# A change to a kernel

A Trainium2 kernel in raw Bass. Each change is traced through the code before it is run; then its result is given, and at the end why.

## The inputs

From the reference program:

~~~python
D_MODEL = 1024
BATCH = 1
SEQ = 1024
DEPTH = 1
CHUNK = 64
POOL_WIDTH = 1024
POOL_WINDOWS = (2, 4, 8, 16)
POOL_GROUPS = len(POOL_WINDOWS)
POOL_GROUP_WIDTH = POOL_WIDTH // POOL_GROUPS
HGRN_WIDTH = 1024
HGRN_EXPAND = 128
HGRN_HEADS = HGRN_WIDTH // HGRN_EXPAND
HGRN_HEAD_V = HGRN_WIDTH // HGRN_HEADS
MIX_WIDTH = POOL_WIDTH + HGRN_WIDTH
IN_WIDTH = 2 * POOL_WIDTH + 4 * HGRN_WIDTH
EPS = 1e-6
MIX_WIDTH_2 = D_MODEL
HEAD_DIM = 64
ATTN_WIDTH = MIX_WIDTH_2 // 2
ATTN_HEADS = ATTN_WIDTH // HEAD_DIM
SGU_WIDTH = MIX_WIDTH_2 - ATTN_WIDTH
SGU_GROUP_DIM = 64
SGU_GROUPS = SGU_WIDTH // SGU_GROUP_DIM
SGU_CHUNK = 128
DILATED_PATTERNS = ((128, 1), (512, 4), (2048, 16))
BLOCK_Q = 128
ROPE_THETA = 500000.0
ROT_DIM = HEAD_DIM // 4
ROT_HALF = ROT_DIM // 2
D_FF = ((8 * D_MODEL // 3 + 255) // 256) * 256
IN_PROJ_WIDTH = 3 * ATTN_WIDTH + 2 * SGU_WIDTH
RMS_EPS = 1e-6
LN_EPS = 1e-5
_drawn_inputs = setup_inputs
def setup_inputs(seed=0):
    out = dict(first_inputs(seed))
    for name, value in second_inputs(seed + 1).items():
        if name != "x":
            out[name + "_2"] = value
    return out
def setup_inputs(seed=0):
    import zlib
    import numpy as np
    out = dict(_drawn_inputs(seed))
    spreads = {}
    factors = {'ada_b': 3.178,
     'pool_scale': 12.975,
     'hgrn_norm_w': 10.055,
     'sgu_ln_gain_2': 6.401,
     'sgu_ln_bias_2': 35.819}
    for name, (base, spread) in spreads.items():
        noise = np.random.default_rng([zlib.crc32(name.encode()), seed]).standard_normal(out[name].shape)
        drawn = base * np.exp(spread * noise) if base else spread * noise
        out[name] = __import__('jax').numpy.asarray(drawn.astype(out[name].dtype))
    for name, factor in factors.items():
        out[name] = (out[name] * factor).astype(out[name].dtype)
    return out
~~~

## The kernel

This version passes the check below. Parts that the changes do not touch are left out, as marked.

~~~python
import math
from contextlib import ExitStack
import numpy as np
import concourse.bass as bass
import concourse.mybir as mybir
F32 = mybir.dt.float32
F32R = mybir.dt.float32r
I32 = mybir.dt.int32
ACT = mybir.ActivationFunctionType
ALU = mybir.AluOpType
AX = mybir.AxisListType
P = 128
D = 1024
S = 1024
KT = D // P
NT = S // P
HALF = 512
# ... lines 18 to 61 left out
OUT = {name: a + 1 for a, name in enumerate(("U2", "U3", "C22", "U4", "C21", "C11", "C12"))}
# ... lines 63 to 65 left out
BANK_OF = {name: b for b, name in enumerate(FIRST_PRODUCTS)}
# ... lines 67 to 70 left out
D_OP = {name: a for a, name in enumerate(DOWN)}
# ... lines 72 to 108 left out
Q_POS = {n: a for a, n in enumerate(Q_ORDER_A)}
# ... lines 110 to 132 left out
OT_MOVED, OT_FULL = 5, 2
T_ORDER = [4, 5, 6, 7, 0, 1, 2, 3]
PAIRS = [T_ORDER[2 * _r:2 * _r + 2] for _r in range(NT // 2)]
M_NORM, M_LN, M_SGU, M_ATT = (0, 1), 8, 9, 10
M_RES = [2, 11, 17]
T_BASE = [0, 2 * KT, 4 * KT, 5 * KT, 6 * KT]
T_END = 8 * KT
X_BANKS = 7
KEEP_WARM = 44
ACC_OPS = KT + 1
CHUNK_BUFS = 4
GATE_PARTS = 2 * KT + 2
def x_turn(half, k):
    return KT * (1 - half) + k
T_SLOTS = {2: [2, 3, 1]}
Q_ORDER = [4, 5, 6, 7, 0, 1, 2, 3]
Q_SLOT = {4: 0, 5: 1, 6: 0, 7: 1, 0: 0, 1: 1, 2: 0, 3: 1}
def program(nc, ap):
    ctx = ExitStack()
    with ctx:
        def sb(name, shape, dt=F32):
            return ctx.enter_context(nc.sbuf_tensor(name, shape, dt))
        def sem(name):
            return ctx.enter_context(nc.semaphore(name))
        h_hi = sb("h_hi", [P, KT, S], F32R)
        h_hi_at = nc.sbuf_base - KT * S * 4
        h_lo = sb("h_lo", [P, KT, S], F32R)
        h_lo_at = nc.sbuf_base - KT * S * 4
        w_raw = sb("w_raw", [P, RAW, 1024])
        w_raw_at = nc.sbuf_base - RAW * 1024 * 4
        w_hi = sb("w_hi", [P, 2, 1024], F32R)
        w_hi_at = nc.sbuf_base - 2 * 1024 * 4
        w_lo = sb("w_lo", [P, 2, 1024], F32R)
        w_lo_at = nc.sbuf_base - 2 * 1024 * 4
# ... lines 167 to 173 stand in the diff
        psum = ctx.enter_context(nc.psum_tensor("psum", [P, 8, HALF], F32))
        def rounded_pages(name, i, n):
            return nc.alloc_sbuf_tensor_at(name, [P, n * PAGE], F32R, offset=arena_at + i * PAGE * 4)
        t4_hi, t3_lo, t3_hi, t1_lo, t4_lo, t1_hi = [
            rounded_pages(name, i, 2).rearrange("p (k c) -> p k c", c=HALF)
            for name, i in (("t4_hi", 0), ("t3_lo", 4), ("t3_hi", 6), ("t1_lo", 8), ("t4_lo", 10), ("t1_hi", 12))]
        gw_more = rounded_pages("gw_more", 20, 3).rearrange("p (q e c) -> p q e c", e=2, c=HALF)
        def page(i, n=1):
            return arena[:, i * PAGE:(i + n) * PAGE]
        def tiles(i, n=NT):
            return page(i, n).rearrange("p (t c) -> p t c", c=PAGE)
        def two_banks(slot):
            return psum[:, 2 * slot:2 * slot + 2, :].rearrange("p b n -> p (b n)")
        def half_bank(n, half):
            return 0 if n == 1 and half == 0 else 4
        def col(name, i=0, n=1):
            return cols[:, VROW[name] + i:VROW[name] + i + n]
        silu_c = st[:, 0:8]
        c_col = silu_c
        mod = st[:, 8:24]
        mul_a = st[:, 24:32]
        lb = st[:, 32:40]
        one_lb = st[:, 40:48]
        lb_tmp = st[:, 48:56]
        ss = st[:, 56:72]
        ms = st[:, 72:80]
        rstd = st[:, 80:88]
        end_decay = st[:, 88:96]
        mean = st[:, 96:104]
        neg_max = st[:, 104:112]
        r_den = st[:, 112:120]
        pos = st[:, 120:128]
        sums = st[:, 128:136]
        ms_half0 = st[:, 136:144]
        ms_pair = [st[:, 144 + 4 * i:148 + 4 * i] for i in range(2)]
        rstd_pair = [st[:, 152 + 4 * i:156 + 4 * i] for i in range(2)]
        den_ = page(26)[:, 0:AH * NT]
        X0 = 0
        ADA = 8
        ACC = 26
        GATE_W = 25
        VECS, SQUARES = 20, 21
        WHOLE = [20, 21]
        FIRST_W = 22
        FIRST_RAW = 18
        GATE_ROW = 26
        NPOST = 25
        MIX = 0
        B_SIG, B_K, B_B, B_Q, B_QE, B_VT, B_V, B_KDT, B_KD, B_ATT = range(16, 26)
        B_SQ = 7
        B_S, B_D, B_K4, B_Q4 = 2, (3, 4, 5), 6, 1
        U_PAGES = [(16, 21), (17, 18)]
        S_A, S_B = 22, 24
        PW = [23, 19]
        RC = 20
        chunk_w = lambda c: page(ADA + 2 * (c % CHUNK_BUFS), 2).rearrange("p (k c) -> p k c", c=2 * P)
        chunk_acc = lambda c, e: page(ACC)[:, 2 * P * (2 * (c % 2) + e):2 * P * (2 * (c % 2) + e + 1)]
        first_ = rounded_pages("first_", FIRST_W, 4).rearrange("p (u e c) -> p u e c", e=2, c=PAGE)
# ... lines 232 to 237 stand in the diff
        mixp = [page(MIX + i) for i in range(16)]
        Y = tiles(16)
        XR = tiles(0)
        XO = tiles(8)
        o_c = {"C11": Y[:, 0:4, 0:HALF], "C12": Y[:, 0:4, HALF:], "C21": Y[:, 4:8, 0:HALF], "C22": Y[:, 4:8, HALF:]}
        o_raw = {"A11": [page(8 + j)[:, 0:HALF] for j in range(OJ)], "A21": [page(8 + j)[:, HALF:] for j in range(OJ)],
                 "A12": [page(j)[:, 0:HALF] for j in range(OJ)], "A22": [page(j)[:, HALF:] for j in range(OJ)]}
        spare = nc.alloc_sbuf_tensor_at("spare", [P, KT * S], F32, offset=h_hi_at).rearrange("p (k c) -> p k c", c=S)
        spare_lo = nc.alloc_sbuf_tensor_at("spare_lo", [P, KT * S], F32, offset=h_lo_at).rearrange("p (k c) -> p k c", c=S)
        o_raw["S3"] = [spare[:, j, 0:HALF] for j in range(OJ)]
        ob = {"B11": spare[:, :, HALF:], "B12": spare_lo[:, :, HALF:], "B22": spare_lo[:, :, 0:HALF], "B21": spare[:, :, 0:HALF]}
        ob.update({"T2": ob["B11"], "T4": ob["B11"], "T3": ob["B12"], "T1": ob["B12"]})
        O_A = {"P1": "A11", "P7": "S3", "P6": "A11", "P5": "A21", "P4": "A22", "P3": "A22", "P2": "A12"}
        oa_ring = nc.alloc_sbuf_tensor_at("oa_ring", [P, RAW * 1024], F32R, offset=w_raw_at).rearrange("p (s e c) -> p s e c", e=2, c=HALF)
        oa_last = rounded_pages("oa_last", 0, 8).rearrange("p (i e h c) -> p i e h c", e=2, h=2, c=HALF)
        def out_a(n):
            return [oa_ring[:, n % 4, e, :] if n < ON - 4 else oa_last[:, n % 4, e, 1, :] for e in range(2)]
        quarter = lambda x: x.rearrange("p a (b c) -> p (a b) c", c=HALF)
        q_tile = {"B11": quarter(w_raw[:, 0:2, :]), "B12": quarter(w_raw[:, 2:4, :]), "T2": page(0, 2).rearrange("p (j c) -> p j c", c=HALF), "T1": page(2, 2).rearrange("p (j c) -> p j c", c=HALF)}
        for name, at in (("B22", w_hi_at), ("B21", w_lo_at)):
            q_tile[name] = nc.alloc_sbuf_tensor_at("q_" + name, [P, 2048], F32, offset=at).rearrange("p (j c) -> p j c", c=HALF)
        Q_TILE = {"P1": "B11", "P7": "B12", "P6": "T2", "P5": "T1", "P4": "B11", "P3": "B22", "P2": "B21"}
        q_raw = {"A11": spare[:, 4:8, 0:HALF], "A21": spare[:, 4:8, HALF:], "A12": spare[:, 0:4, 0:HALF], "A22": spare[:, 0:4, HALF:],
                 "S3": page(20, 2).rearrange("p (j c) -> p j c", c=HALF)}
        qa_ring = rounded_pages("qa_ring", 8, 4).rearrange("p (s e c) -> p s e c", e=2, c=HALF)
        q_first = rounded_pages("q_first", 4, 4).rearrange("p (s e c) -> p s e c", e=2, c=HALF)
        qa_last = rounded_pages("qa_last", 12, 2).rearrange("p (s e c) -> p s e c", e=2, c=HALF)
        def q_a(n):
            if n in (24, 25):
                return [h_hi[:, 2 * n - 44 + e, HALF:] for e in range(2)]
            x = q_first[:, n] if n < QJ else qa_ring[:, n % 4] if n < QN - 2 else qa_last[:, n - (QN - 2)]
            return [x[:, e, :] for e in range(2)]
        def q_b2(n):
            return [h_lo[:, n % 8, e * HALF:(e + 1) * HALF] for e in range(2)]
# ... lines 272 to 301 left out
        as_raw = {name: halves(24, 2)[:, a, :] for a, name in enumerate(("S1", "S2", "S3", "S4"))}
# ... lines 303 to 318 left out
        plain_a21 = rounded_pages("plain_a21", 26, 1)
        plain_w = {"A11": w_slot("S2"), "A12": w_slot("S1"), "A22": w_slot("A22"), "A21": [plain_a21[:, 0:HALF], plain_a21[:, HALF:]]}
        s_raw = {name: page(14 + a // 2)[:, (a % 2) * HALF:(a % 2 + 1) * HALF] for a, name in enumerate(("S1", "S2", "S3", "S4"))}
# ... lines 322 to 353 left out
        sq_done, ln_done, rs_done, o1_done, o_done = (sem("sq_done"), sem("ln_done"), sem("rs_done"),
                                                      sem("o1_done"), sem("o_done"))
        pu_done, pgs_done, pg_done, win_step, pd_done, pm_full, pmix_done, pw_in, rc_in = (
            sem("pu_done"), sem("pgs_done"), sem("pg_done"), sem("win_step"), sem("pd_done"), sem("pm_full"),
            sem("pmix_done"), sem("pw_in"), sem("rc_in"))
# ... lines 359 to 410 left out
        def _(sp):
# ... lines 412 to 428 left out
            for s, c in enumerate((C_F, C_GH, C_V, C_Q)):
# ... lines 430 to 432 left out
            for s, c in enumerate((C_F, C_GH, C_V, C_Q)):
# ... lines 434 to 481 left out
            for i, g in enumerate(G_ORDER):
# ... lines 483 to 515 left out
            for b, blk in enumerate(IN2_BLOCKS):
# ... lines 517 to 639 left out
        def _(pool):
            unit_scale = ones[:].rearrange("p (a n) -> p a n", a=1).to_broadcast([P, KT, P])
            def split(u, s, landed, after, by_act=0):
# ... lines 643 to 645 left out
                if after is not None:
# ... lines 647 to 718 left out
            for a, s in enumerate(IN2_SLOTS):
# ... lines 720 to 782 left out
            for a, name in enumerate(("A11", "A21", "A12", "A22")):
# ... lines 784 to 815 left out
            def pair_lo(i, par):
                for q, name in enumerate(PRODUCTS):
# ... lines 818 to 828 left out
        def _(pe):
# ... lines 830 to 852 left out
            def transposes(n, src, order=range(KT), ready=None):
                ring = T_SLOTS[n]
                for a, k in enumerate(order):
                    if ready is not None and ready[a]:
# ... lines 857 to 859 left out
                    for t in range(NT):
                        o = two_banks(ring[a % len(ring)])[:, t * P:(t + 1) * P]
# ... lines 862 to 866 left out
            def transpose_half(n, half, ks, src=None):
                for k in ks:
# ... lines 869 to 871 left out
                    for a in range(4):
                        t = 4 * half + a
                        mm = pe.transpose(psum[:, half_bank(n, half) + k % 4, a * P:(a + 1) * P], (Y if src is None else src)[:, t, k * P:(k + 1) * P], ident[:])
# ... lines 875 to 896 left out
            def chunk_sums(c):
                pe.wait_ge(ada_acc, ACC_OPS * (c + 1))
                pe.wait_ge(mod_done, max(2 * c, 1))
                for a in range(2):
                    mm = pe.matmul(acc_mm[:, 2 * c + a:2 * c + a + 1], chunk_acc(c, 0)[:, a * P:(a + 1) * P], ones[:, 0:1], start=True, stop=True)
# ... lines 902 to 912 left out
            for _ in range(KEEP_WARM):
                pe.matmul(psum[:, X_BANKS, 0:P], ones[:], ones[:], start=True, stop=True)
# ... lines 915 to 928 left out
            def task_t0(h):
                pe.wait_ge(vt_done, h + 1)
                if not (type(h) is int and h == 0):
                    pe.wait_ge(ln_done, h)
                for i in range(NT):
                    mm = pe.transpose(blocks128(two_banks(2), i), blocks128(page(B_VT), i), ident[:])
                mm.then_inc(task_full, 1)
            def task_t1(h):
                pe.wait_ge(kdec_done, h + 1)
                if not (type(h) is int and h == 0):
                    pe.wait_ge(o1_done, h)
                for i in range(NT):
                    mm = pe.transpose(blocks128(two_banks(3), i), blocks128(page(B_KDT), i), ident[:])
                mm.then_inc(task_full, 1)
            def task_base(h):
                pe.wait_ge(v_done, h + 1)
                pe.wait_ge(kq4_done, 2 * h + 2)
                for i in range(NT):
                    mm = pe.matmul(blocks128(two_banks(2), i), blocks128(page(B_K4), i), blocks128(page(B_Q4), i), start=True, stop=True)
                mm.then_inc(task_full, 1)
            def task_span(h, j):
                if j < 2:
                    pe.wait_ge(kd_done, h + 1)
                else:
                    pe.wait_ge(pick_done, NL * h + (j - 1))
                pe.wait_ge(lvl_done, NL * h + j + 1)
                w = SPANS[j]
                for i in range(NT):
                    kq = blocks128(page(B_D[j % 3]), i)
                    late = kq.rearrange("p (n u w) -> p n u w", u=2, w=w)[:, :, 1, :]
                    rows = 64 if w == 64 else P
                    o = psum[0:rows, SPAN_BANK[j], 64 * i:64 * (i + 1)].rearrange("p (n w) -> p n w", w=w)
                    mm = pe.matmul(o, kq[:, 0:rows], late, start=True, stop=True)
                mm.then_inc(task_full, 1)
            def task_u(h):
                pe.wait_ge(base_done, h + 1)
                pe.wait_ge(kd_done, h + 1)
                for i in range(NT - 1):
                    mm = pe.matmul(blocks128(two_banks(2), i), blocks128(KD, i), blocks128(V, i), start=True, stop=True)
                mm.then_inc(task_full, 1)
            def task_o(h):
                pe.wait_ge(pick_done, NL * h + NL)
                pe.wait_ge(s_done, (NT - 1) * h + NT - 1)
                pe.wait_ge(qe_done, h + 1)
                for i in range(NT):
                    mm = pe.matmul(blocks128(two_banks(3), i), blocks128(V, i), blocks128(ATTN, i), start=True, stop=(i == 0))
                    if i:
# ... lines 976 to 984 stand in the diff
                z(0, 0)
                if not first:
                    task_o(h - 1)
                z(0, 1)
                if not first:
# ... lines 990 to 997 stand in the diff
                task_span(h, 1)
                task_u(h)
                z(2, 1)
                task_span(h, 2)
                z(3, 0)
                task_span(h, 3)
                z(3, 1)
                task_span(h, 4)
            for i in range(2 * KT - X_BANKS, 2 * KT):
                pe.wait_ge(*xt_taken(i))
            for k in range(KT):
                if k + 1 < KT:
                    chunk_sums(k + 1)
                if k < KT - 1:
                    pe.wait_ge(first_ready, 2 * k + 2)
                else:
                    ready(3)
                pe.wait_ge(hi_done, 2 * k + 2)
                pe.wait_ge(lo_done, 2 * k + 2)
                for u in range(3):
                    for half in range(2):
                        mm = first_k(u, half, k)
                    if k == KT - 1:
                        mm.then_inc(w_used, 1)
                first_k(3, 0, k)
            pe.wait_ge(mod_done, 2 * KT + 1)
            for k in range(KT):
                mm = first_k(3, 1, k)
            mm.then_inc(w_used, 1)
            def gate_rows():
                pe.wait_ge(gate_acc, GATE_PARTS)
                pe.wait_ge(pmix_done, 4)
                for n in range(2):
                    mm = pe.matmul(psum[:, 6 + n, :], ones[:], page(ACC)[:, n * HALF:(n + 1) * HALF], start=True, stop=True)
                mm.then_inc(mod_mm, 1)
            def z_half(it, j, half):
                if half == 0:
                    if type(it) is int and j == 1:
# ... lines 1036 to 1038 left out
                mm = fm_half(j % 2, two_banks(j % 2), half)
# ... lines 1040 to 1049 left out
            def pool_unit(g, j):
                pool_slot(g, j)
                z_unit(U_POOL + 4 * g + j, j, two_banks(j % 2))
# ... lines 1053 to 1070 left out
            def pool_half(j, half):
# ... lines 1072 to 1074 left out
                mm = fm_half(j % 2, two_banks(j % 2), half)
# ... lines 1076 to 1138 left out
            for a, j in enumerate(IN2_SLOTS):
# ... lines 1140 to 1145 left out
            def tm_block(u, js, on_last, free, order=range(NT)):
                for j in js:
                    pe.wait_ge(w_ready, u + (j + 1))
                    for kk in range(2):
                        k = 2 * j + kk
                        for a, t in enumerate(order):
                            if k == 0 and free is not None:
# ... lines 1153 to 1161 left out
            for g in range(SGU_G):
                mm = pe.transpose(blocks128(two_banks(0), g), blocks128(page(SPAT), g), ident[:])
# ... lines 1164 to 1168 left out
            def qk_pair(m):
# ... lines 1170 to 1173 left out
                for c0 in range(0, w, HALF):
                    c1 = min(c0 + HALF, w)
                    o = [two_banks(e)[:, c0:c1] for e in range(2)]
# ... lines 1177 to 1186 left out
            def p_t(n):
# ... lines 1188 to 1190 left out
                for j in range(n // AH + 1):
                    mm = pe.transpose(blocks128(two_banks(2), j), blocks128(probs[n % 4], j), ident[:])
# ... lines 1193 to 1209 left out
            def q_transpose(k):
                for t in range(NT):
                    mm = pe.transpose(blocks128(two_banks(Q_SLOT[k]), t), (att_o, u_b)[k // 4][:, t, (k % 4) * P:(k % 4 + 1) * P], ident[:])
# ... lines 1213 to 1357 left out
            for q, name in enumerate(SECOND_PRODUCTS):
# ... lines 1359 to 1375 left out
            def gu_pair(i):
                for q, name in enumerate(PRODUCTS):
# ... lines 1378 to 1418 left out
        def _(act):
# ... lines 1420 to 1437 left out
            A(lb_tmp, ones[:, 0:8], ACT.Sqrt)
# ... lines 1439 to 1441 left out
            def take_hi(n, mul=None, order=range(KT)):
                for a, k in enumerate(order):
                    act.wait_ge(tr_full, T_BASE[n] + a + 1)
                    src = two_banks(T_SLOTS[n][a % len(T_SLOTS[n])])
                    if mul is None:
# ... lines 1447 to 1454 left out
            def x_square(i, t):
# ... lines 1456 to 1458 left out
                A(page(SQUARES), tiles(X0)[:, t, :], ACT.Square, accum_out=ss[:, t:t + 1]).then_inc(ss_done, 2)
# ... lines 1460 to 1471 left out
            for i, t in enumerate((4, 5)):
                x_square(i, t)
            x_root(1)
            for i, t in enumerate((0, 1)):
# ... lines 1476 to 1501 left out
                    first_round(k + 2)
            act.wait_ge(lb_step, 1)
            A(lb_tmp, lb_tmp, ACT.Exp).then_inc(silu_done, 1)
            bB, qe, vt = page(B_B), page(B_QE), page(B_VT)
            def span_exp(h, j):
                act.wait_ge(d_done, NL * h + j + 1)
                A(page(B_D[j % 3]), page(B_D[j % 3]), ACT.Exp).then_inc(e_done, 1)
            def base_exp(h):
                act.wait_ge(d4_done, h + 1)
                A(page(B_K4), page(B_Q4), ACT.Exp, scale=-1.0).then_inc(e4_done, 1)
                A(page(B_Q4), page(B_Q4), ACT.Exp).then_inc(e4_done, 1)
            def front(it, z0):
                act.wait_ge(w_used, z0 + 1)
                if not (type(it) is int and it == 0):
                    act.wait_ge(fc_done, it)
                A(page(B_SIG), two_banks(0), ACT.Sigmoid).then_inc(sig_done, 1)
            def gate_sig(it):
                act.wait_ge(w_used, 4 * it + 2)
                A(mix_slot(it), two_banks(1), ACT.Sigmoid).then_inc(gsig_done, 1)
            def log_f(it):
                act.wait_ge(fc_done, it + 1)
                A(bB, bB, ACT.Ln).then_inc(lf_done, 1)
            def decays(it):
                act.wait_ge(b_done, it + 1)
                A(end_decay, bB.rearrange("p (c t) -> p c t", t=P)[:, :, P - 1], ACT.Exp).then_inc(end_done, 1)
                act.wait_ge(dk_done, it + 1)
                A(page(B_KDT), page(B_KDT), ACT.Exp).then_inc(ek_done, 1)
            def take_q(it, z0, slot=1):
                act.wait_ge(w_used, z0 + 4)
                if not (type(it) is int and it == 0):
                    act.wait_ge(lvl_done, NL * it)
                copy(page(B_Q), two_banks(slot)).then_inc(q_done, 1)
            def take_v(it, z0, slot=0):
                act.wait_ge(w_used, z0 + 3)
# ... lines 1536 to 1554 stand in the diff
                A(page(B_SQ), two_banks(2), ACT.Ln, scale=1.0 / P, bias=EPS).then_inc(ln_done, 1)
                act.wait_ge(ln_done, h + 1)
                A(page(B_SQ), page(B_SQ), ACT.Exp, scale=-0.5).then_inc(rs_done, 1)
            def mix_slot(it):
                return arena[:, bass.ds((MIX + 8 + it) * PAGE, PAGE)]
            front(0, 0)
            gate_sig(0)
            take_v(0, 0, 2)
            log_f(0)
            take_q(0, 0, 3)
            decays(0)
            def step(it):
                h = it - 1
                begin(h)
# ... lines 1569 to 1576 stand in the diff
                take_v(it, 4 * it)
                log_f(it)
                take_q(it, 4 * it)
                decays(it)
            step(1)
            with act.Fori(2, HEADS) as it:
                step(it)
            def pool_in(g, j):
                act.wait_ge(w_used, U_POOL + 4 * g + j + 1)
                if j % 2 == 0:
                    if g >= 2:
                        act.wait_ge(pm_full, 2 * (g - 2) + 2)
                    copy(page(U_PAGES[g % 2][j // 2]), two_banks(0)).then_inc(pu_done, 1)
                else:
                    A(mixp[2 * G_ORDER[g] + j // 2], two_banks(1), ACT.Sigmoid).then_inc(pgs_done, 1)
            h = HEADS - 1
            begin(h)
# ... lines 1594 to 1603 stand in the diff
            pool_in(0, 2)
            act.wait_ge(task_full, TASKS * h + TASK_BASE)
            pool_in(0, 3)
            o_squares(h)
            act.dma_start(page(PW[1]).rearrange("p (g c d) -> p g c d", g=2, c=2),
                          ap["pool_w"][0, 2:4].rearrange("g (c p) d -> p g c d", p=P)).then_inc(pw_in, 16)
            act.dma_start(page(RC)[:, 0:64], ap["k_inv_count"]).then_inc(rc_in, 16)
            pool_in(1, 0)
            o_norm(h)
            for j in range(1, 4):
                pool_in(1, j)
            for g in range(2, GROUPS):
                for j in range(4):
                    pool_in(g, j)
            def take_p1(i, par):
                act.wait_ge(gp_done, NPR * i + 1)
                copy(p1_of[par], psum[:, BANK_OF["A11"], :]).then_inc(p1_done, 2 if type(i) is int and i == 1 else 1)
            def take_b11(mul, ks):
                for k in ks:
                    act.wait_ge(tr_full, T_BASE[4] + k + 1)
                    src = psum[:, 4 + k % 4, :]
                    A(x_hi[("B11", "B21")[k // 4]][:, k % 4, :], src, ACT.Identity, scale=mul(k)).then_inc(hi_done, 1)
            def out_hi(n, name, j):
                if n >= 4:
                    act.wait_ge(o_step, n - 3)
                if name == "P4" and j == 0:
                    act.wait_ge(pmix_done, 8)
                x = {"P7": "S3", "P6": "S2", "P5": "S1", "P3": "S4"}.get(name)
                if x is not None:
                    act.wait_ge(o_ssum, O_BASE + O_POOL[x] + j + 1)
                copy(out_a(n)[0], o_raw[O_A[name]][j]).then_inc(o_hi, 1)
                act.wait_ge(*landed_b(O_TILE[name], j))
                copy(out_b(n)[0], ob[O_TILE[name]][:, j, :]).then_inc(o_hi, 1)
            def out_square(name, t, i, col_, e=0):
                act.wait_ge(o_sums, (O_BASE, Q_C0)[e] + O_C[name] + (2 * t + 1 if name == "C22" else t + 1))
                if e or i:
                    act.wait_ge(ysq_done, 16 * e + i)
                A(page((24, 25)[e])[:, 0:HALF], o_c[name][:, t, :], ACT.Square, accum_out=ss[:, col_:col_ + 1]).then_inc(ysq_done, 1)
# ... lines 1642 to 1649 left out
            def out_x(pair, e=0):
                x = (XO, XR)[e]
                for a, t in enumerate(PAIRS[pair]):
                    act.wait_ge(res_done, NT * e + 2 * pair + a + 1)
                    act.wait_ge(ss_done, (NT, 32)[e] + 2 * pair + a)
                    A(page(25), x[:, t, :], ACT.Square, accum_out=ss[:, t:t + 1]).then_inc(ss_done, 1)
# ... lines 1656 to 1722 left out
            def gelu(b, dst, kw):
                for a, t in enumerate(T_ORDER):
# ... lines 1725 to 1731 left out
            for t in range(NT):
                if t:
                    act.wait_ge(var_done, 4 + t)
                A(JUNK3, vs_b[:, t, :], ACT.Square, bias=mean[:, t:t + 1], accum_out=ss[:, t:t + 1]).then_inc(var_done, 1)
# ... lines 1736 to 1738 left out
            copy(page(SPAT_T), two_banks(0)).then_inc(spat_tr, 1)
            take_hi(2)
            N = AH * NT
            def pt_copy(n):
# ... lines 1743 to 1746 left out
                copy(probs_t[n % 3][:, 0:w], two_banks(2)[:, 0:w]).then_inc(pt_done, 1)
            def mix_square(x, i, t, col_):
                act.wait_ge(ss_done, 16 + i)
                A(JUNK3, x[:, t, :], ACT.Square, accum_out=ss[:, col_:col_ + 1]).then_inc(ss_done, 1)
            def q_raw_copy(k):
                act.wait_ge(tr_full, T_BASE[3] + Q_ORDER.index(k) + 1)
                A(spare[:, k, :], two_banks(Q_SLOT[k]), ACT.Identity, scale=cols[:, VROW["attn_out_norm_2"] + k:VROW["attn_out_norm_2"] + k + 1]).then_inc(hi_done, 2)
            def q_hi_a(n, name, j):
# ... lines 1755 to 1759 left out
                if x is not None:
# ... lines 1761 to 1766 left out
            def q_hi_b(n, name, j):
# ... lines 1768 to 1770 left out
                if x is not None:
# ... lines 1772 to 1775 left out
            for n in range(N + 2):
# ... lines 1777 to 1796 left out
                if n == N - 1:
                    A(lb_tmp, ones[:, 0:8], ACT.Sqrt)
# ... lines 1799 to 1833 left out
            def q_x(t):
                i = T_ORDER.index(t)
                act.wait_ge(res_done, NT + i + 1)
                A(Y[:, t, :], XR[:, t, :], ACT.Square, accum_out=ss[:, t:t + 1]).then_inc(ss_done, 1)
                act.dma_start(x_mid[1][t], XR[:, t, :]).then_inc(spilled_a if i < 4 else spilled_b if t < 2 else spilled[1], 16)
            def q_square(t):
                act.wait_ge(o_sums, Q_C0 + Q_C11[t])
                act.wait_ge(ysq_done, 24 + 2 * t)
                A(page(25), Y[:, t, :], ACT.Square, accum_out=ss[:, NT + t:NT + t + 1]).then_inc(ysq_done, 2)
# ... lines 1843 to 1895 left out
            def b_taken(k):
                act.wait_ge(tr_full, T_BASE[4] + KT + 2 * k + 2)
                for e, name in enumerate(("B12", "B22")):
# ... lines 1899 to 1901 left out
            def t_hi(k):
                for a, (name, raw) in enumerate((("T1", r11), ("T3", r22), ("T2", t2_raw))):
# ... lines 1904 to 1950 left out
            def gu_pair(i, par, order, then, settled, ahead=False):
                for q, name in enumerate(order):
# ... lines 1953 to 1976 left out
            def square(y, t, col_, ready, i):
                act.wait_ge(sums_out, OUT0 + ready)
                act.wait_ge(ysq_done, 32 + i)
                A(h_lo[:, 7, 0:HALF], y[:, t, :], ACT.Square, accum_out=ss[:, col_:col_ + 1]).then_inc(ysq_done, 1)
# ... lines 1981 to 1983 left out
            for n in range(4, DN):
                round_a(n)
                round_b(n)
                if n == DJ:
                    A(lb_tmp, ones[:, 0:8], ACT.Sqrt)
# ... lines 1989 to 2004 left out
        def _(dve):
# ... lines 2006 to 2015 left out
            def take_lo(n, mul=None, order=range(KT)):
                for a, k in enumerate(order):
                    dve.wait_ge(hi_done, T_BASE[n] + a + 1)
                    src = two_banks(T_SLOTS[n][a % len(T_SLOTS[n])])
                    hi = h_hi[:, k, :].bitcast(F32)
                    if mul is None:
# ... lines 2022 to 2030 left out
            dve.memset(ones[:], 1.0).then_inc(ones_set, 1)
# ... lines 2032 to 2086 left out
            for i, t in enumerate((6, 7)):
# ... lines 2088 to 2092 left out
            for i, t in enumerate((2, 3)):
# ... lines 2094 to 2118 left out
            def gate_g(it):
                dve.wait_ge(gsig_done, it + 1)
                m = arena[:, bass.ds((MIX + 8 + it) * PAGE, PAGE)]
                TT(m, m, two_banks(1), ALU.mult).then_inc(g_done, 1)
            def gate_f(it):
                dve.wait_ge(sig_done, it + 1)
                dve.wait_ge(lb_step, 5)
                i = it
                TS(sig, sig, one_lb[:, bass.ds(i, 1)], lb[:, bass.ds(i, 1)], ALU.mult, ALU.add).then_inc(f_done, 1)
                dve.wait_ge(f_done, it + 1)
                TS(kk_, sig, -1.0, 1.0, ALU.mult, ALU.add).then_inc(k_done, 1)
                TS(bb, sig, F_MIN, None, ALU.max).then_inc(fc_done, 1)
            def decay_sums(it):
                dve.wait_ge(lf_done, it + 1)
                for c in range(NT):
                    x = dve.tensor_tensor_scan(b_chunks[:, c, :], ones[:], b_chunks[:, c, :], 0.0, ALU.mult, ALU.add)
                x.then_inc(b_done, 1)
            def decayed_keys(it):
                dve.wait_ge(b_done, it + 1)
                kdt = page(B_KDT)
                TT(kdt.rearrange("p (c t) -> p c t", t=P), b_chunks[:, :, P - 1:P].to_broadcast([P, NT, P]), b_chunks, ALU.subtract).then_inc(dk_done, 1)
                dve.wait_ge(ek_done, it + 1)
                TT(kdt, kdt, kk_, ALU.mult).then_inc(kdec_done, 1)
            def halves(x, w):
                return x.rearrange("p (n u w) -> p n u w", u=2, w=w)
            def span_d(h, j):
                w = SPANS[j]
                d, b4 = halves(page(B_D[j % 3]), w), halves(bb, w)
                ref = b4[:, :, 0, w - 1:w].to_broadcast([P, S // (2 * w), w])
                if j >= 3:
                    dve.wait_ge(task_full, TASKS * h + SPAN_TASK[j - 3])
                TT(d[:, :, 1, :], b4[:, :, 1, :], ref, ALU.subtract)
                TT(d[:, :, 0, :], ref, b4[:, :, 0, :], ALU.subtract).then_inc(d_done, 1)
            def base_d(h):
                x, b4 = page(B_Q4), bb.rearrange("p (n w) -> p n w", w=BASE)
                TT(page(B_K4)[:, 0:S // BASE], b4[:, :, 0], b4[:, :, BASE - 1], ALU.add).then_inc(d4_ref, 1)
# ... lines 2155 to 2163 stand in the diff
                e, k4, q4 = halves(page(B_D[j % 3]), w), halves(kk_, w), halves(qq, w)
                dve.wait_ge(e_done, NL * h + j + 1)
                TT(e[:, :, 0, :], e[:, :, 0, :], k4[:, :, 0, :], ALU.mult)
                TT(e[:, :, 1, :], e[:, :, 1, :], q4[:, :, 1, :], ALU.mult).then_inc(lvl_done, 1)
            att3 = page(B_ATT).rearrange("p (i t) -> p i t", t=P)
            base_mask = lvl_mask[:, 0:P].rearrange("p (a t) -> p a t", a=1).to_broadcast([P, NT, P])
            def base_pick(h):
                dve.wait_ge(const_in, 32)
                dve.wait_ge(att_zero, 1)
                dve.wait_ge(task_full, TASKS * h + TASK_BASE)
                dve.copy_predicated(att3, base_mask, two_banks(2).rearrange("p (i t) -> p i t", t=P)).then_inc(base_done, 1)
            def pick(h, j, at):
                w = SPANS[j]
                dve.wait_ge(const_in, 32)
                dve.wait_ge(task_full, at[j][0])
                dve.wait_ge(pick_done if j else base_done, at[j][1])
                nb = P // (2 * w)
                data = psum[:, SPAN_BANK[j], :]
                m = lvl_mask[:, P + 64 * j:P + 64 * (j + 1)]
                if w == 64:
                    to = page(B_ATT).rearrange("p (n u w) -> p n u w", u=2, w=w)[0:64, :, 1, :]
                    dve.tensor_copy(to, data[0:64].rearrange("p (n w) -> p n w", w=w)).then_inc(pick_done, 1)
                else:
                    to = page(B_ATT).rearrange("p (i n u w) -> p i n u w", i=NT, u=2, w=w)[:, :, :, 1, :]
                    data = data.rearrange("p (i n w) -> p i n w", i=NT, w=w)
                    m = m.rearrange("p (a n w) -> p a n w", a=1, w=w).to_broadcast([P, NT, nb, w])
                    dve.copy_predicated(to, m, data).then_inc(pick_done, 1)
            def states(h):
                dve.wait_ge(task_full, TASKS * h + TASK_U)
                dve.wait_ge(end_done, h + 1)
                sst = page(B_S)
                for c in range(NT - 1):
                    u = two_banks(2)[:, c * P:(c + 1) * P]
                    if c == 0:
                        dve.tensor_copy(sst[:, 0:P], u).then_inc(s_done, 1)
# ... lines 2199 to 2211 stand in the diff
                if not (type(h) is int and h == 0):
                    back_3(h - 1)
                span_kq(h, 1)
                span_d(h, 2)
                base_pick(h)
                span_kq(h, 2)
                pick(h, 0, at)
                span_d(h, 3)
                gate()
                pick(h, 1, at)
                span_d(h, 4)
                states(h)
                span_kq(h, 3)
                span_kq(h, 4)
                pick(h, 2, at)
                f()
                pick(h, 3, at)
                pick(h, 4, at)
            def back_3(h):
                dve.wait_ge(rs_done, h + 1)
                t1 = page(B_SQ)
                STT(t1, two_banks(3), col("hgrn_norm_w"), t1, ALU.mult, ALU.mult).then_inc(o1_done, 1)
                dve.wait_ge(o1_done, h + 1)
                dve.wait_ge(g_done, h + 1)
                m = arena[:, bass.ds((MIX + 8 + h) * PAGE, PAGE)]
                TT(m, m, t1, ALU.mult).then_inc(o_done, 1)
            gate_f(0)
            gate_g(0)
            decay_sums(0)
            decayed_keys(0)
            dve.memset(page(B_ATT), 0.0).then_inc(att_zero, 1)
            def step(it):
                def next_f():
                    gate_f(it)
# ... lines 2246 to 2250 left out
            def pool_gate(g, j):
                dve.wait_ge(pgs_done, 2 * g + j + 1)
                m = mixp[2 * G_ORDER[g] + j]
                TT(m, m, two_banks(1), ALU.mult).then_inc(pg_done, 1)
# ... lines 2255 to 2265 left out
                    dve.tensor_copy(dst[:, 0:w], src[:, 0:w]).then_inc(win_step, 1)
                    steps[0] += 1
                    wstep(TT(dst[:, w:S], src[:, w:S], src[:, 0:S - w], ALU.add))
                    src, w = dst, 2 * w
                dve.wait_ge(rc_in, 16)
                wstep(TT(src[:, 0:w], src[:, 0:w], page(RC)[:, 16 * G_ORDER[g]:16 * G_ORDER[g] + w], ALU.mult))
                TT(u[:, 0:w], src[:, 0:w], u[:, 0:w], ALU.subtract).then_inc(win_step, 1)
                steps[0] += 1
                STT(u[:, w:S], src[:, w:S], 1.0 / w, u[:, w:S], ALU.mult, ALU.subtract).then_inc(pd_done, 1)
                dve.wait_ge(pd_done, 2 * g + c + 1)
            def pool_out(g):
                for dt in range(2):
                    dve.wait_ge(pm_full, 2 * g + dt + 1)
                    dve.wait_ge(pg_done, 2 * g + dt + 1)
                    m = mixp[2 * G_ORDER[g] + dt]
                    STT(m, two_banks(2 + dt), col("pool_scale", 2 * G_ORDER[g] + dt), m, ALU.mult, ALU.mult).then_inc(pmix_done, 1)
            def gate_sum(m):
                k, h = m // 2, m % 2
                acc = page(ACC)[:, h * HALF:(h + 1) * HALF]
                dve.wait_ge(gate_in[h], 16 * (k + 1))
                if k:
                    dve.wait_ge(gate_acc, m - 1)
                if k == 0:
                    TS(acc, gate_part[h], silu_c[:, 0:1], None, ALU.mult).then_inc(gate_acc, 1)
                elif k < KT:
                    STT(acc, gate_part[h], silu_c[:, k:k + 1], acc, ALU.mult, ALU.add).then_inc(gate_acc, 1)
                else:
                    TT(acc[0:1, :], acc[0:1, :], gate_part[h][0:1, :], ALU.add).then_inc(gate_acc, 1)
            def gate_rows():
                dve.wait_ge(mod_mm, KT + 2)
                dve.wait_ge(row_in, 32)
                TT(gate_row, two_banks(3), page(NPOST), ALU.mult).then_inc(mod_done, 1)
            gate_sums = {(1, 1): range(0, 5), (2, 0): range(5, 10), (2, 1): range(10, 14), (3, 0): range(14, 18)}
            h = HEADS - 1
# ... lines 2300 to 2305 stand in the diff
            for g in range(1, GROUPS):
                for c in range(2):
                    window(g, c)
                    if g > 1 or c:
                        pool_gate(g, c)
                    for m in gate_sums.get((g, c), ()):
                        gate_sum(m)
                if g == GROUPS - 1:
                    gate_rows()
                pool_out(g - 1)
            def take_b11(mul, ks):
                for k in ks:
                    name = ("B11", "B21")[k // 4]
                    dve.wait_ge(hi_done, T_BASE[4] + k + 1)
                    STT(x_lo[name][:, k % 4, :], psum[:, 4 + k % 4, :], mul(k), x_hi[name][:, k % 4, :].bitcast(F32),
                        ALU.mult, ALU.subtract).then_inc(lo_done, 1)
            def out_lo(n, name, j):
                dve.wait_ge(o_hi, 2 * n + 1)
                hi, lo = out_a(n)
                TT(lo, o_raw[O_A[name]][j], hi.bitcast(F32), ALU.subtract).then_inc(oa_lo, 1)
            def product_sum(p, t):
                bank = psum[:, 4 * (p % 2) + t, :]
                c11_, c12_, c21_, c22_ = [o_c[x][:, t, :] for x in ("C11", "C12", "C21", "C22")]
                dve.wait_ge(o_step, (p + 1) * OJ if p < NPR - 1 else ON - O_TAIL + t + 1)
                if p == 1:
                    dve.wait_ge(o_p1, O_BASE + t + 1)
                    TT(c21_, bank, c11_, ALU.add).then_inc(o_sums, 1)
                elif p == 2:
                    TT(c12_, bank, c11_, ALU.add).then_inc(o_sums, 1)
                elif p == 3:
                    dve.wait_ge(o_sums, O_BASE + O_C["U3"] + t + 1)
                    TT(c22_, bank, c21_, ALU.add).then_inc(o_sums, 1)
                    TT(c12_, bank, c12_, ALU.add).then_inc(o_sums, 1)
                elif p == 4:
# ... lines 2340 to 2356 left out
            def out_ms(r, y, x, e=0):
                m = ms_pair[r % 2]
                if y is not None:
# ... lines 2360 to 2363 left out
                if x is not None:
# ... lines 2365 to 2368 left out
            def out_rstd(r, y, x, e=0):
                m, rs, X = ms_pair[r % 2], rstd_pair[r % 2], (XO, XR)[e]
                dve.wait_ge(sqrt_done, M_RES[e] + r + 1)
                cs = slice(0 if y is not None else 2, 4 if x is not None else 2)
                dve.reciprocal(rs[:, cs], m[:, cs]).then_inc(rstd_done, 1)
                dve.wait_ge(rstd_done, M_RES[e] + r + 1)
                if x is not None:
                    t = PAIRS[x][0]
                    TS(Y[:, t, :], X[:, t, :], rs[:, 2:3], None, ALU.mult).then_inc(xn_done, 1)
                if y is not None:
                    for a, t in enumerate(PAIRS[y]):
# ... lines 2380 to 2491 left out
            def in2_copy(b, dst, scale):
                if b == 0:
                    dve.wait_ge(spilled[0], 16 * NT)
                for a, t in enumerate(T_ORDER):
# ... lines 2496 to 2499 left out
                    if scale is None:
# ... lines 2501 to 2544 left out
            def q_raw_copy(k):
                dve.wait_ge(tr_full, T_BASE[3] + Q_ORDER.index(k) + 1)
                TS(spare[:, k, :], two_banks(Q_SLOT[k]), cols[:, VROW["attn_out_norm_2"] + k:VROW["attn_out_norm_2"] + k + 1], None, ALU.mult).then_inc(lo_done, 2)
# ... lines 2548 to 2554 left out
            def pt_copy(n):
# ... lines 2556 to 2559 left out
                dve.tensor_copy(probs_t[n % 3][:, 0:w], two_banks(2)[:, 0:w]).then_inc(pt_done, 1)
            for n in range(AH * NT):
# ... lines 2562 to 2566 left out
                dve.tensor_tensor_reduce(probs[n % 4][:, 0:w], two_banks(n % 2)[:, 0:w], BIAS[:, PAGE - w:PAGE], -1.0, F_BIG,
# ... lines 2568 to 2759 left out
            def sum_next(i, par, name):
# ... lines 2761 to 2768 left out
                order = SECOND_PRODUCTS if type(i) is int and i == 1 else PRODUCTS
# ... lines 2770 to 2965 left out
def constants():
# ... lines 2967 to 2969 left out
    for j, w in enumerate(SPANS):
# ... lines 2971 to 2978 left out
    return {
        "k_ident": np.eye(P, dtype=np.float32),
        "k_level_mask": mask,
        "k_tril": np.tril(np.ones((P, P), np.float32)),
# ... lines 2983 to 3004 left out
~~~

## The check

Each version is built for the chip and then run in the instruction-level simulator with its race detector on. The run must end, and the outputs must be finite and agree with the reference within bounds. A version can fail by a data race, a semaphore race, a deadlock, NaN or inf, wrong values, a read of memory that it has not written, or a refusal by the build. The simulator fills memory that was never written with NaN and refuses most reads of bytes that still belong to an earlier tile.

## Change 1, to the kernel above

~~~diff
--- before.py
+++ after.py
@@ -167,7 +167,8 @@
         arena = sb("arena", [P, 27 * PAGE])
         arena_at = nc.sbuf_base - 27 * PAGE * 4
         ident = sb("ident", [P, P])
-        ones = sb("ones", [P, P])
+        ones_r = sb("ones_r", [P, P], F32R)
+        ones = ones_r[:].bitcast(F32)
         cols = sb("cols", [P, VROWS])
         lvl_mask = sb("lvl_mask", [P, P + NL * 64], I32)
         st = sb("st", [P, 160])
@@ -232,6 +233,7 @@
         first_hi, first_lo = [first_[:, :, e, :] for e in range(2)]
         first_raw = page(FIRST_RAW, 2).rearrange("p (u c) -> p u c", c=PAGE)
         first_raw_k = lambda s: (first_raw if s < 2 else w_raw)[:, s, :].rearrange("p (k c) -> p k c", c=P)
+        sq_hi, sq_lo = [rounded_pages(name, i, 1)[:] for name, i in (("sq_hi", B_D[2]), ("sq_lo", B_SQ))]
         gate_part = [page(GATE_W)[:, h * HALF:(h + 1) * HALF] for h in range(2)]
         acc_mm = psum[:, X_BANKS, P:P + 2 * KT]
         gate_row = page(GATE_ROW)
@@ -976,9 +978,10 @@
                         mm = pe.matmul(blocks128(two_banks(3), i), blocks128(SST, i - 1), blocks128(page(B_QE), i), start=False, stop=True)
                 mm.then_inc(task_full, 1)
             def task_ms(h):
-                pe.wait_ge(sq_done, h + 1)
-                for half in range(2):
-                    mm = pe.matmul(psum[:, 4 + half, :], ones[:], page(B_SQ)[:, half * HALF:(half + 1) * HALF], start=True, stop=True)
+                for e, sq in enumerate((sq_hi, sq_lo)):
+                    pe.wait_ge(sq_done, 3 * h + (2 + e))
+                    for half in range(2):
+                        mm = pe.matmul(psum[:, 4 + half, :], ones_r[:], sq[:, half * HALF:(half + 1) * HALF], start=(e == 0), stop=(e == 1))
                 mm.then_inc(task_full, 1)
             def head(h, z):
                 first = type(h) is int and h == 0
@@ -990,8 +993,8 @@
                     task_ms(h - 1)
                 z(1, 0)
                 task_t0(h)
+                z(1, 1)
                 task_t1(h)
-                z(1, 1)
                 task_base(h)
                 task_span(h, 0)
                 z(2, 0)
@@ -1536,19 +1539,21 @@
                 copy(vt, two_banks(slot)).then_inc(vt_done, 1)
             def begin(h):
                 base_exp(h)
+                if not (type(h) is int and h == 0):
+                    o_squares(h - 1)
                 span_exp(h, 0)
                 span_exp(h, 1)
-                if not (type(h) is int and h == 0):
-                    o_squares(h - 1)
                 act.wait_ge(b_done, h + 1)
                 A(qe, bB, ACT.Exp).then_inc(eb_done, 1)
-            def take_vk(h):
+            def take_vt(h):
                 act.wait_ge(task_full, TASKS * h + 1)
                 copy(page(B_V), two_banks(2)).then_inc(v_done, 1)
+            def take_kd(h):
                 act.wait_ge(task_full, TASKS * h + 2)
                 copy(page(B_KD), two_banks(3)).then_inc(kd_done, 1)
             def o_squares(h):
                 act.wait_ge(task_full, TASKS * h + TASK_O)
+                A(sq_hi, two_banks(3), ACT.Square).then_inc(sq_done, 1)
                 A(page(B_SQ), two_banks(3), ACT.Square).then_inc(sq_done, 1)
             def o_norm(h):
                 act.wait_ge(task_full, TASKS * h + TASK_MS)
@@ -1569,8 +1574,9 @@
                 front(it, 4 * it)
                 if not (type(it) is int and it == 1):
                     o_norm(h - 1)
-                take_vk(h)
+                take_vt(h)
                 span_exp(h, 2)
+                take_kd(h)
                 gate_sig(it)
                 span_exp(h, 3)
                 span_exp(h, 4)
@@ -1594,10 +1600,11 @@
             act.wait_ge(fc_done, HEADS)
             pool_in(0, 0)
             o_norm(h - 1)
-            take_vk(h)
+            take_vt(h)
+            span_exp(h, 2)
+            take_kd(h)
             act.dma_start(page(PW[0]).rearrange("p (g c d) -> p g c d", g=2, c=2),
                           ap["pool_w"][0, 0:2].rearrange("g (c p) d -> p g c d", p=P)).then_inc(pw_in, 16)
-            span_exp(h, 2)
             pool_in(0, 1)
             span_exp(h, 3)
             span_exp(h, 4)
@@ -2155,9 +2162,10 @@
                 dve.wait_ge(d4_ref, h + 1)
                 ref = page(B_K4)[:, 0:S // BASE].rearrange("p (n a) -> p n a", a=1).to_broadcast([P, S // BASE, BASE])
                 STT(x.rearrange("p (n w) -> p n w", w=BASE), ref, -0.5, b4, ALU.mult, ALU.add).then_inc(d4_done, 1)
-            def base_kq(h):
+            def base_k(h):
                 dve.wait_ge(e4_done, 2 * h + 2)
                 TT(page(B_K4), page(B_K4), kk_, ALU.mult).then_inc(kq4_done, 1)
+            def base_q(h):
                 TT(page(B_Q4), page(B_Q4), qq, ALU.mult).then_inc(kq4_done, 1)
             def span_kq(h, j):
                 w = SPANS[j]
@@ -2199,13 +2207,19 @@
                     else:
                         dve.wait_ge(s_done, (NT - 1) * h + c)
                         STT(sst[:, c * P:(c + 1) * P], sst[:, (c - 1) * P:c * P], end_decay[:, c:c + 1], u, ALU.mult, ALU.add).then_inc(s_done, 1)
+            def squares_lo(h):
+                dve.wait_ge(sq_done, 3 * h + 2)
+                TT(sq_lo, page(B_SQ), sq_hi.bitcast(F32), ALU.subtract).then_inc(sq_done, 1)
             def spans(h, gate, f):
                 at = [(TASKS * h + SPAN_TASK[j], NL * h + j if j else h + 1) for j in range(NL)]
                 base_d(h)
                 span_d(h, 0)
                 span_d(h, 1)
                 dve.wait_ge(q_done, h + 1)
-                base_kq(h)
+                base_k(h)
+                if not (type(h) is int and h == 0):
+                    squares_lo(h - 1)
+                base_q(h)
                 span_kq(h, 0)
                 dve.wait_ge(eb_done, h + 1)
                 TT(qe, qe, qq, ALU.mult).then_inc(qe_done, 1)
@@ -2300,6 +2314,7 @@
             spans(h, lambda: pool_gate(0, 0), lambda: pool_gate(0, 1))
             dve.wait_ge(task_full, TASKS * h + TASK_O)
             window(0, 0)
+            squares_lo(h)
             window(0, 1)
             back_3(h)
             pool_gate(1, 0)
~~~

### Trace

1. The hunks, in order.
 - `ones` becomes `ones_r` (F32R, [P, P], 512 B per partition as before) plus an F32 bitcast view.
 - `sq_hi` is an F32R name on page `B_D[2]` = 5, and `sq_lo` on page `B_SQ` = 7.
 - `task_ms` runs four F32R matmuls into banks 4 and 5, with waits on `sq_done` at 3h+2 and 3h+3.
 - `head` issues `z(1, 1)` before `task_t1`.
 - `begin` puts `o_squares(h - 1)` before the two `span_exp` calls.
 - `take_vk` splits into `take_vt` and `take_kd`, with `span_exp(h, 2)` between them, in the loop and in the tail.
 - `o_squares` gains a Square into `sq_hi`.
 - `base_kq` splits, with `squares_lo(h - 1)` in between.
 - The tail gets `squares_lo(h)` between the two windows of group 0.

2. Counts on `sq_done`. Head 0: ScalarE increments to 1 and 2, `squares_lo(0)` waits for 3·0+2 = 2 and makes it 3. PE waits for 2, then 3. Head 3: ScalarE gives 10 and 11, VectorE waits for 11 and gives 12, PE waits for 11 and 12. Head 7: 22, 23, then 24. Could ScalarE's first increment for head h arrive before VectorE's for h-1 and satisfy a wait wrongly? `o_squares(h)` waits for `task_full` at `TASK_O` of h. PE issues that task after `task_ms(h - 1)`, which waited for 3h. The increments are therefore ordered.

3. Page 5, before the `sq_hi` write. Its earlier user is span 2 of the same head: `span_d`, `span_exp`, `span_kq`, then PE's `task_span(h, 2)`. `o_squares(h)` waits for `task_o(h)`. Matmuls complete in program order, as the Trainium skill says in its TensorE page, so span 2 has been read. Spans 3 and 4 use `B_D[j % 3]`, pages 3 and 4.

4. Page 5, after the write. The next writer is `span_d(h, 2)`, which has no wait of its own at j = 2. Can it overwrite squares PE still reads? In `spans(h)` it follows `back_3(h - 1)`, whose `dve.wait_ge(rs_done, h + 1)` with h-1 needs `o_norm(h - 1)`. That waits for `TASK_MS`, incremented by the last of the four matmuls. The overwrite waits for that chain.

5. Page 7. `o_squares(h-1)` writes fp32 squares there; the previous user is `back_3(h - 2)`, ahead of VectorE's picks of head h-1, and `task_o(h-1)` waits for those picks. `squares_lo` then reads page 7 and `sq_hi` after both Squares (the wait covers both) and writes page 7 in place at the same elements. The Ln in `o_norm` writes page 7 only after `TASK_MS`, so after PE has read `sq_lo`.

6. PSUM. With `start=(e == 0)` the order is bank 4 start, bank 5 start, bank 4 add, bank 5 add. No PE work stands between them and each bank holds one open group, so the second start clears only bank 5. The result is sum(hi)+sum(lo). `task_t0(h)` still waits for `ln_done` before reusing banks 4 and 5. Both Squares read banks 6 and 7, and `task_t1(h)` waits for `o1_done`, after `back_3` has read them.

7. Values. `sq_hi` is the square rounded on write and `sq_lo` the rounded remainder from an identical fp32 Square of the same PSUM, so the split loses little; ones are exact at 1.0. This follows the hi/lo form used by `take_hi` and `take_lo`.

8. Deadlock around the loop, head h = 3. ScalarE: `base_exp(3)`, `o_squares(2)`, spans 0 and 1, `eb_done`. `o_squares(2)` needs `task_o(2)`, which needs the picks, states and qe of head 2; all are earlier on VectorE than `spans(3)`. VectorE: `base_k(3)` needs `e4_done` 8, issued before `o_squares(2)`. `squares_lo(2)` needs 8 on `sq_done`. `base_q` then brings `kq4_done` to 8, the value `task_base(3)` wants. `q_done` comes from the previous ScalarE step. No edge leads back.

9. `span_exp(h, 2)` before `take_kd`. It needs `d_done` at NL·h+3, from `span_d(h, 2)`. That comes after `back_3(h - 1)` (needs `o_norm(h-1)`, earlier on ScalarE) and `span_kq(h, 1)` (needs `e_done` NL·h+2, from `begin`). Does anything before it need `kd_done`? Only PE's spans and `task_u` do, and VectorE first waits for those tasks in `base_pick`, after `span_d(h, 2)`. For h = 0, `back_3` is skipped. The cycle does not form.

10. `z(1, 1)` moved up. It writes the second half of `two_banks(1)`, bank 3; `z(1, 0)` runs before it and handles the slot wait in omitted lines. `task_t1` writes banks 6 and 7. The increments of `task_full` keep the order t0, t1, base. `gate_sig` reads the pair only after `w_used`, and its position stays after `take_kd`, which `task_t1` feeds after `z(1, 1)`. What feeds the weights is omitted, but `w_used` only comes earlier.

11. Tail. The DMA into `PW[0]` = 23 = `B_KDT` still follows `take_kd`, which waits for `task_t1`. On VectorE, `squares_lo(7)` follows `window(0, 0)`, so `task_ms(7)` now depends on that window. The window's printed waits include `rc_in`, and ScalarE issues that DMA before `o_norm(7)`; `pool_in(0, 0)` has supplied its page. Neither needs `task_ms(7)`. RC = 20 is `B_QE`, free after `TASK_O`. The window's scratch pages 22 and 24 are not 5 or 7.

12. Pool mixing pages 0 to 7 overlap page 5. `pool_in(0, 1)` and `pool_in(0, 3)` write pages 2·`G_ORDER[0]` and the next; the list is omitted, but the first of these writes precedes the end of the spans, while page 4 is still a live span page, so group 0 cannot own pages 4 and 5 in passing code. Later sigmoid writes (`pool_in(1, 1)` on) follow `o_norm(7)`, after PE's last read of `sq_hi` and after `squares_lo(7)`. Page 7's later users wait as before on `back_3`.

13. Operand legality. Both operands of the new matmul are F32R, N = 512, one bank. `squares_lo` has two SBUF inputs starting at partition 0, so no cross-quadrant case arises. ScalarE reads PSUM and writes 4-byte SBUF. `ones[:]`, `ones[:, 0:1]` and the broadcast are slices of an F32 access pattern. One question stays: `dve.memset(ones[:], 1.0)` writes F32R storage through its F32 view. The Trainium skill does not say whether a builder check demands a rounded write; the value is exact, and the tensor itself is declared F32R. Nothing printed turns this into a refusal.

14. Weighing. The riskiest new access is `sq_hi` on page 5 against `span_d(h, 2)`; `dve.wait_ge(rs_done, h + 1)` in `back_3` closes it. Counts, banks and waits agree through first, middle and last heads. The remaining doubts are the F32 memset under an F32R operand and the omitted waits. The expectation is that the version passes.

Verdict before the run: it passes the check (chance of passing: 75 in 100).

### Result

The version passed the check. It also gave the right result on a Trainium2 chip.

## Why change 1 passed

A near version failed with a data race:

~~~text
RaceCondition: Single-core race (core 0)
READ(arena) without proper synchronization with prior op WRITE(arena) that updates pw_in to 16, but this READ only waited on pw_in >= 0. The prior op is SDMA packets on HWDGE queue of Activation (qActDynamicHW) engines 0,1,2,3,4,5,6,7,8,9,10,11,12,13,14,15 (#15 on engine 0).
Prior Instruction I-8524 : ACT DMACopy out=[dt.float32@arena_set+23552:[[27648, 128], [256, 4], [1, 256]]] in=[dt.float32@pool_w_set:[[256, 128], [32768, 4], [1, 256]]] queue=qActDynamicHW mode=Copy oob_is_err=True cce_op=AluOpType.bypass single_packet=False ant_dge_precooked=True  update:S[pw_in]+=16
[cut]
~~~

From that version to this one:

~~~diff
--- before.py
+++ after.py
@@ -1602,8 +1602,8 @@
             o_norm(h - 1)
             take_vt(h)
+            span_exp(h, 2)
+            take_kd(h)
             act.dma_start(page(PW[0]).rearrange("p (g c d) -> p g c d", g=2, c=2),
                           ap["pool_w"][0, 0:2].rearrange("g (c p) d -> p g c d", p=P)).then_inc(pw_in, 16)
-            span_exp(h, 2)
-            take_kd(h)
             pool_in(0, 1)
             span_exp(h, 3)
~~~

The tightest place is the tail of ScalarE's stream. The DMA into `page(PW[0])` fills page 23, because `PW = [23, 19]`. Page 23 is also `B_KDT`, which PE reads in `task_t1` through `blocks128(page(B_KDT), i)`.

The split makes the waits unequal. `take_vt(h)` waits only for `TASKS * h + 1`, which covers `task_t0`. `take_kd(h)` waits for `TASKS * h + 2`, the increment on the last transpose of `task_t1`. Here the DMA is issued after `take_kd(h)`, so page 23 has been read before the write can start.

In the near version the DMA stood between `take_vt(h)` and `take_kd(h)`. Its message names I-8524, an Activation-queue write at `arena_set+23552`. Since 23552 = 23·1024, that is page 23. The message reports a read that waited only on `pw_in >= 0`. The print is cut before the reader; likely it is a `task_t1` transpose. The lines that differ put `span_exp(h, 2)` and `take_kd(h)` ahead of the DMA.

In the kernel before the change, `take_vk(h)` held both waits ahead of the DMA. The deciding rule comes from the code and the message: a DMA may overwrite a page that another engine's compute read last only after its issuing engine has waited for a count that covers that read. This version passed the simulator check and, separately, gave the right result on the chip.

The trace in hindsight. The forecast was right. Step 11 decided the place the near version broke: the DMA into page 23 "still follows `take_kd`, which waits for `task_t1`". The trace closed it in passing and named another access as the riskiest.

One detail of step 9 is wrong: `base_pick` waits for `TASK_BASE`, and `task_base` does not wait for `kd_done`. VectorE first waits for a span task in `pick(h, 0, at)`, which is later still, so the step's conclusion stands. 

Step 10 rested partly on omitted weight and slot waits, and step 12 inferred the pages of group 0 without the `G_ORDER` list. The build and run settle step 13's doubt about the memset through the F32 view: it was not refused. They also show that the omitted waits caused no failure in this run.

To carry over. When a helper holding two waits is split, check each later DMA in that engine's stream that reuses a page: it must stay behind the half whose wait covers that page's last reader, or behind another wait that covers that read.
